# A change to a kernel

A Trainium2 kernel in raw Bass. Each change is traced through the code before it is run; then its result is given, and at the end why.

## The inputs

From the reference program:

~~~python
D_MODEL = 1024
BATCH = 1
SEQ = 256
DEPTH = 1
N_HEADS = 8
HEAD_DIM = 128
ATTN_WIDTH = N_HEADS * HEAD_DIM
ROPE_THETA = 10000.0
IDX_HEADS = 8
IDX_DIM = 64
IDX_TOPK_MAX = 256
Q_BLOCK = 32
SGU_GROUPS = 8
SGU_WIDTH = 1024
SGU_GROUP_DIM = SGU_WIDTH // SGU_GROUPS
CHUNK = 128
N_GROUPS = 4
EXPERTS_PER_GROUP = 8
N_EXPERTS = N_GROUPS * EXPERTS_PER_GROUP
TOP_K_INNER = 2
D_EXPERT = 256
NORM_EPS = 1e-6
SPLIT_SIZES = (ATTN_WIDTH, ATTN_WIDTH, ATTN_WIDTH,
               IDX_HEADS * IDX_DIM, IDX_DIM, IDX_HEADS,
               SGU_WIDTH, SGU_WIDTH,
               D_MODEL, D_MODEL)
D_IN_PROJ = sum(SPLIT_SIZES)
HEAD_DIM_2 = 64
A_HEADS = 4
B_HEADS = 4
C_HEADS = 8
C_KV_HEADS = 2
A_W = A_HEADS * HEAD_DIM_2
B_W = B_HEADS * HEAD_DIM_2
C_QW = C_HEADS * HEAD_DIM_2
C_KVW = C_KV_HEADS * HEAD_DIM_2
N_BRANCH = 3
IN_SIZES = (A_W, A_W, A_W, B_W, B_W, B_W, B_HEADS, C_QW, C_KVW, C_KVW, D_MODEL, D_MODEL, D_MODEL)
IN_COLS = sum(IN_SIZES)
MOBA_BLOCK = 256
def setup_inputs(seed=0):
    out = dict(first_inputs(seed))
    for name, value in second_inputs(seed + 1).items():
        if name != "x":
            out[name + "_2"] = value
    return out
def setup_inputs(seed=0):
    import zlib
    import numpy as np
    out = dict(_drawn_inputs(seed))
    spreads = {}
    factors = {'sgu_norm_g': 2.796,
     'b_router_group': 4.862,
     'b_router_expert': 3.831,
     'ln1_2': 2.712,
     'sinks_2': 5.041,
     'conv_b_2': 3.824,
     'ln2_2': 3.273}
    for name, (base, spread) in spreads.items():
        noise = np.random.default_rng([zlib.crc32(name.encode()), seed]).standard_normal(out[name].shape)
        drawn = base * np.exp(spread * noise) if base else spread * noise
        out[name] = __import__('jax').numpy.asarray(drawn.astype(out[name].dtype))
    for name, factor in factors.items():
        out[name] = (out[name] * factor).astype(out[name].dtype)
    return out
~~~

## The kernel

This version passes the check below. Parts that the changes do not touch are left out, as marked.

~~~python
import numpy as np
import concourse.bass as bass
from concourse import mybir
from contextlib import ExitStack
P = 128
S = 256
NT = S // P
D = 1024
KT = D // P
HEADS = 8
IDX_HEADS = 8
IDX_DIM = 64
# ... lines 13 to 15 left out
EXPERTS = 32
FE = 256
BANK = 512
UNIT = 512
STAGES = 2
QUAD = 4
TOPK_ROUNDS = SELECT // 8
POOL_SPLITS = (("pc", 0),)
CAP = P // QUAD
QUADS = EXPERTS // QUAD
# ... lines 26 to 29 left out
WIDTH = {"kiwi": P, "vvf": 388, "qbkc": 384}
# ... lines 31 to 38 left out
VA0, QB0, FB0, QC0, KC0, VC0, GATE0 = 512, 768, 1536, 1540, 2052, 2180, 2308
C_G1, C_SGU, C_LN1, C_LN2, C_CONVB, C_TAP0, C_TAP1, C_TAP2 = 0, 8, 16, 24, 32, 76, 120, 164
# ... lines 41 to 67 left out
    def unit(name, i, fills, dmas=1):
# ... lines 69 to 155 left out
    units_one = len(units)
    for half in range(2):
        steps.append({"op": "split", "unit": units_one, "half": half})
    for half in range(2):
# ... lines 160 to 239 left out
        after = next(n for n, s in enumerate(steps) if (s.get("kind"), s.get("i")) == behind)
# ... lines 241 to 251 left out
    for half in range(2):
# ... lines 253 to 256 left out
    counts, where = {"pj": 0, "at": 0}, {}
# ... lines 258 to 275 left out
def two_blocks(nc, a, out):
# ... lines 277 to 280 left out
    units, units_one, steps, counts, where = schedule()
    ctx = ExitStack()
    with ctx:
# ... lines 284 to 287 left out
        r32 = mybir.dt.float32r
# ... lines 289 to 292 left out
        def at_kib(name, kib, shape, dt=fp32):
            return nc.alloc_sbuf_tensor_at(name, shape, dt, offset=base + int(kib * KIB))
# ... lines 295 to 304 left out
        x_hi = at_kib("x_hi", 104, [P, KT, S], r32)
        x_lo = at_kib("x_lo", 112, [P, KT, S], r32)
# ... lines 307 to 331 left out
        wide_g = at_kib("wide_g", 0, [P, D])
# ... lines 333 to 362 left out
        forget = [v_tok[:, 0, 640:D], v_tok[:, 1, 640:D], qk[:, 13 * S:13 * S + 384], qk[:, 13 * S + 384:16 * S]]
# ... lines 364 to 366 left out
        vec = at_kib("vec", 204, [P, 216])
        small = at_kib("small", 204.875, [P, 288])
        r_row = at_kib("r_row", 206, [P, S])
        w_forget = at_kib("w_forget", 207.125, [P, KT, HEADS_B])
# ... lines 371 to 379 stand in the diff
            return small[:, used[0] - n:used[0]]
        iota32 = cell(CAP)
# ... lines 382 to 390 left out
        npass_i = cell(1).bitcast(i32)
# ... lines 392 to 406 left out
        spread = qk[:, 512:768]
        xg = [qk[:, c:c + D].rearrange("p (k c) -> p k c", k=KT) for c in (768, 2560)]
        silu_g, act_tok = qk[:, 1792:2048], qk[:, 2048:2304]
        act_feat = qk[:, 2304:2560].rearrange("p (f c) -> p f c", f=2)
        y_slots = [qk[:, c:c + D] for c in (768, 2560)]
# ... lines 412 to 415 left out
        ps = ctx.enter_context(nc.psum_tensor("ps", [P, 8, BANK], fp32))
# ... lines 417 to 419 left out
        first_in, first_hi = [sem("first_in0"), sem("first_in1")], sem("first_hi")
        scat0, left_scat, rstd2_ready = sem("scat0"), sem("left_scat"), sem("rstd2_ready")
# ... lines 422 to 432 left out
        bias_out, bias_in, normf_in, lnf_in, out_done = sem("bias_out"), sem("bias_in"), sem("normf_in"), sem("lnf_in"), sem("out_done")
        pj_full, at_full = sem("pj_full"), sem("at_full")
# ... lines 435 to 440 left out
        xf_act, xf_dve = sem("xf_act"), sem("xf_dve")
# ... lines 442 to 454 left out
        up_last_in, down_last_in = sem("up_last_in"), [sem("down_last_in0"), sem("down_last_in1")]
        pick_ready, gate_pick_ready = sem("pick_ready"), sem("gate_pick_ready")
        gather_a, gather_b, spread_full, spread_ready = sem("gather_a"), sem("gather_b"), sem("spread_full"), sem("spread_ready")
        xg_a, xg_b, up_a, up_full = sem("xg_a"), sem("xg_b"), sem("up_a"), sem("up_full")
        silu_ready, act_ready, act_tr, actf_ready = sem("silu_ready"), sem("act_ready"), sem("act_tr"), sem("actf_ready")
        down_a, down_b, y_a, y_b, scattered = sem("down_a"), sem("down_b"), sem("y_a"), sem("y_b"), sem("scattered")
# ... lines 461 to 478 left out
        def pj_wait_free(eng, n):
            if n >= 4:
                eng.wait_ge(pj_free[n % 4], n // 4)
# ... lines 482 to 495 left out
        def norm_bank(i, b):
            if i == 0:
                return (1, 2, 3, 5)[b]
            at = next(n for n, s in enumerate(steps) if s["op"] == "norm" and s["i"] == i)
            after = next(s for s in steps[at:] if s["op"] in ("pj", "ffn"))
            return (after.get("n", 0) + b) % 4
        def wait_split(eng, n, half=1):
            done = [s for s in steps if s["op"] == "split" and (s["unit"], s["half"]) <= (n, half)]
            pool = sum(s["pool"] for s in done)
            first = 2 if n > 0 else half + 1
            eng.wait_ge(lo_ready, first + len(done) - pool)
            if pool:
                eng.wait_ge(pool_lo_ready, pool)
# ... lines 509 to 518 left out
        def split_pair(n):
            if n < units_one:
                return w_hi[:, n % STAGES, :], w_lo[:, n % STAGES, :]
            return ff_pair(n % STAGES)
# ... lines 523 to 526 left out
        def staged3(n, cols=UNIT):
            return staged(n)[:, 0:KT * cols].rearrange("p (k c) -> p k c", c=cols)
        def parts(pair, cols=UNIT):
            return [w[:, 0:KT * UNIT // cols * cols].rearrange("p (k c) -> p k c", c=cols) for w in pair]
        def first_parts(half):
            ks, cols = slice(half * KT // 2, (half + 1) * KT // 2), WIDTH["vvf"]
            hi, lo = parts(split_pair(units_one), cols)
# ... lines 534 to 565 left out
        def expert_up(p, half, j, last=False):
# ... lines 567 to 577 left out
        def expert_down(p, j, last=False):
            if last:
                return down_last[j]
            if p == 0:
                return moe_down[:, j, :, :]
            return (down_odd_a if j < 2 else down_odd_b)[:, j % 2, :, :]
        def out2(h):
            kind, qt, _, half, _, _ = head2(h)
            return slice(half * HD2, half * HD2 + HD2), {"a": qt, "b": qt - 2, "c": qt - 4}[kind]
        @block.sync
        def _(eng):
            w_in = a["w_in"][0].rearrange("(k p) n -> p k n", p=P)
            w_in2 = a["w_in_2"][0].rearrange("(k p) n -> p k n", p=P)
            wa = a["w_branch_a"][0].rearrange("(k p) n -> p k n", p=P)
            wb = a["w_branch_b"][0].rearrange("(k p) n -> p k n", p=P)
# ... lines 593 to 598 stand in the diff
                if name == "kiwi":
                    eng.dma_start(staged3(n, P), w_in[:, :, KI0:KI0 + P]).then_inc(full, 16)
                elif name in first:
                    c = first[name] + i * UNIT
                    eng.dma_start(staged3(n), w_in[:, :, c:c + UNIT]).then_inc(full, 16)
                elif name in ("wa", "wb", "wo", "wo2"):
# ... lines 605 to 615 stand in the diff
                    eng.dma_start(dst[:, :, 256:384], w_in2[:, :, KC0:KC0 + 128]).then_inc(full, 16)
                elif name == "qka":
                    for half in range(2):
                        ks = slice(half * KT // 2, (half + 1) * KT // 2)
                        eng.dma_start(staged3(n)[:, ks, :], w_in2[:, ks, 0:UNIT]).then_inc((second_in, full)[half], 16)
                elif name == "kbvb":
                    eng.dma_start(staged3(n), w_in2[:, :, 1024:1024 + UNIT]).then_inc(full, 16)
                elif name == "qc":
                    dst = staged(n).rearrange("p (k i j c) -> p k i j c", k=KT, j=2, c=HD2)
                    src = w_in2[:, :, QC0:QC0 + UNIT].rearrange("p k (j i c) -> p k j i c", j=2, c=HD2)
                    for j in range(2):
                        for k in range(KT):
                            eng.dma_start(dst[:, k, :, j, :], src[:, k, j, :, :]).then_inc(full, 16)
                elif name == "g2":
                    c = GATE0 + i * UNIT
                    eng.dma_start(staged3(n), w_in2[:, :, c:c + UNIT]).then_inc(full, 16)
                elif name == "pab":
                    dst = staged(n).rearrange("p (k c) -> p k c", c=D)
                    eng.dma_start(dst[:, 0:2, :], a["w_pa_2"][0].rearrange("(k p) n -> p k n", p=P)).then_inc(full, 16)
                    eng.dma_start(dst[:, 2:4, :], a["w_pb_2"][0].rearrange("(k p) n -> p k n", p=P)).then_inc(full, 16)
                elif name == "pc":
                    dst = staged(n).rearrange("p (k c) -> p k c", c=D)
# ... lines 638 to 666 left out
            w_down = a["w_expert_out"][0].rearrange("e (p f) n -> p e f n", p=P)
            low, high = range(0, 2), range(2, 4)
# ... lines 669 to 686 left out
            def load_rest(it0):
                def next_quad(i, p):
                    eng.wait_ge(up_a, i * 2 + 1 + p + it0)
                    load_up(i * 2 + 2 + p, p, 0)
                    eng.wait_ge(up_full, i * 2 + 1 + p + it0)
# ... lines 692 to 694 left out
                    eng.wait_ge(down_b, i * 2 + 1 + p + it0)
                with eng.Fori(0, QUADS // 2 - 2) as i:
# ... lines 697 to 699 left out
                next_quad(QUADS // 2 - 2, 0)
                load_down(QUADS - 2, 0)
                eng.wait_ge(up_a, QUADS - 2 + it0)
                load_up(QUADS - 2, 0, 1, last=True)
                eng.wait_ge(up_full, QUADS - 2 + it0)
                load_up(QUADS - 1, 1, 0, last=True)
# ... lines 706 to 716 stand in the diff
                if n >= STAGES:
                    wait_split(eng, n - STAGES)
# ... lines 719 to 721 left out
                if (units[n]["name"], units[n]["i"]) == ("v", 1):
                    eng.dma_start(w_forget[:, :, :], w_in2[:, :, FB0:FB0 + HEADS_B]).then_inc(forget_in, 16)
                if (units[n]["name"], units[n]["i"]) == ("ga", 0):
                    eng.wait_ge(rope_parts, 11)
                    eng.wait_ge(at_full, where["score", IDX_HEADS - 1] + 1)
                    load_down(1, 1, range(1, 2))
                if (units[n]["name"], units[n]["i"]) == ("wb", 1):
                    eng.wait_ge(at_full, where["av", HEADS - 1] + 1)
# ... lines 730 to 736 left out
            for half in range(2):
                wait_split(eng, units_one - 2, half)
# ... lines 739 to 741 left out
            for half in range(2):
                wait_split(eng, units_one - 1, half)
                load_up(0, 0, 0, range(2 + half, 3 + half))
            eng.wait_ge(pj_full, units[units_one - 2]["read"])
            load_up(0, 0, 1, low)
            load_down(0, 0, low)
            eng.wait_ge(wo_read, 1)
            load_down(0, 0, high)
            eng.wait_ge(wo_read, 2)
            load_down(1, 1, range(3, 4))
            eng.wait_ge(pj_full, units[units_one - 1]["read"])
            load_up(0, 0, 1, high)
            load_down(1, 1, range(2, 3))
            load_rest(0)
            eng.wait_ge(npass_ready, 1)
# ... lines 757 to 762 stand in the diff
                    eng.wait_ge(down_b, r * QUADS - 1)
                    load_down(0, 0)
                    eng.wait_ge(down_b, r * QUADS)
                    load_up(1, 1, 0)
# ... lines 767 to 773 stand in the diff
                    eng.wait_ge(bias_out, 16)
# ... lines 775 to 784 stand in the diff
                load(n)
            w_up2 = a["w_up_2"][0].rearrange("(k p) (b n) -> b p k n", p=P, b=2)
            w_down2 = a["w_down_2"][0].rearrange("(f p) n -> p f n", p=P)
            def load_ff_up(u, p):
# ... lines 789 to 791 left out
                cols = slice(u * 256, u * 256 + 256) if static else bass.ds(u * 256, 256)
                for b in range(2):
                    dst = ff_stage(p).rearrange("p (k b c) -> p k b c", k=KT, b=2)[:, :, b, :]
                    eng.dma_start(dst, w_up2[b][:, :, cols]).then_inc(ff_up_in[p], 16)
# ... lines 796 to 802 left out
            eng.wait_ge(at_full, where["mt", 3] + 1)
# ... lines 804 to 810 left out
            eng.dma_start(wide_g2, a["ln_f_2"].unsqueeze(0).broadcast_to([P, D])).then_inc(lnf_in, 16)
# ... lines 812 to 824 left out
        def _(eng):
            mm = eng.matmul
            eng.wait_ge(consts_ready, 3)
            def three(out, still, moving, first, last):
# ... lines 829 to 834 stand in the diff
                    coming.pop(0)[1]()
            def by_features(bank, c0, w, c, x=(x_hi, x_lo), f0=0, k0=0, kt=KT):
# ... lines 837 to 841 left out
            def by_tokens(bank, c0, n, t, w, c, x=(x_hi, x_lo), ks=range(KT)):
                for k in ks:
# ... lines 844 to 846 left out
                return last
            def by_rows(bank, w, f, ks):
# ... lines 849 to 855 stand in the diff
            def keys_by_features(bank, w):
                for half in range(2):
                    coming.pop(0)
                for k in range(KT):
                    if k % (KT // 2) == 0:
                        wait_split(eng, 0, k // (KT // 2))
                    eng.wait_ge(xf_act, k + 1)
                    mm(ps[:, bank, 0:S], w[0][:, k, 0:P], x_hi[:, k, :], start=k == 0, stop=False)
                    mm(ps[:, bank, 0:S], w[1][:, k, 0:P], x_hi[:, k, :], start=False, stop=False)
                for k in range(KT):
                    eng.wait_ge(xf_dve, k + 1)
                    last = mm(ps[:, bank, 0:S], w[0][:, k, 0:P], x_lo[:, k, :], start=False, stop=k == KT - 1)
                return last
            def high_parts_first(bank, unit, w):
                for half in range(2):
                    coming.pop(0)
                    eng.wait_ge(hi_ready, hi_count(unit, half))
                    for m in range(2):
                        for k in range(half * KT // 2, (half + 1) * KT // 2):
                            for x in (x_hi, x_lo):
                                mm(ps[:, bank, m * S:(m + 1) * S], w[0][:, k, m * P:(m + 1) * P], x[:, k, :],
                                   start=(m, k) == (0, 0) and x is x_hi, stop=False, skip_group_check=True)
                for half in range(2):
                    wait_split(eng, unit, half)
                    for m in range(2):
                        for k in range(half * KT // 2, (half + 1) * KT // 2):
# ... lines 882 to 890 stand in the diff
                    wait_split(eng, s["unit"])
                elif s["first"] and kind != "qka":
                    for half in range(2):
                        coming.append((half * KT // 2, (lambda half=half: eng.wait_ge(first_hi, half + 1)) if kind == "vvf"
# ... lines 895 to 939 left out
                elif kind in ("wo", "wo2") and i == 0:
                    ahead = 4 if kind == "wo" else 6
                    by_tokens(bank, 0, BANK, 0, w, 0, ks=range(0, ahead))
                    for inner in steps:
                        if inner.get("inside") == (kind, 0):
                            fill_at(inner)
                    last = by_tokens(bank, 0, BANK, 0, w, 0, ks=range(ahead, KT))
# ... lines 947 to 970 stand in the diff
                elif kind == "kbvb":
                    if i == 1:
# ... lines 973 to 986 left out
                last.then_inc(pj_full, 1)
# ... lines 988 to 1133 left out
            def open_banks(t):
                for b in (2 * t, 2 * t + 1):
                    eng.wait_ge(at_free[b], (where["lg", 0] - b) // 4 + 1)
                    mm(ps[:, 4 + b, :], ident[:, :].bitcast(bf16)[:, 0:P], tri[:, :].bitcast(bf16), start=True, stop=True,
                       skip_group_check=True).then_inc(bank_open, 1)
            def route():
                def gather_of(half, t):
                    for kk in range(4):
                        k = 4 * half + kk
                        last = mm(ps[:, half, kk * P:(kk + 1) * P], xs_tok[:, t, k * P:(k + 1) * P],
                                  pick[:, t, :, :].rearrange("p e c -> p (e c)"), start=(t == 0 and kk == 0), stop=(t == 1),
                                  skip_group_check=True)
# ... lines 1146 to 1167 left out
                mm(ps[:, 2, 0:32], tri[:, 0:P], chosen[:, 1, :], start=False, stop=True).then_inc(rank_full, 1)
                for t in range(NT):
                    last = mm(ps[:, 3, 0:32], tri[:, P:S], chosen[:, t, :], start=(t == 0), stop=(t == 1))
                last.then_inc(rank_full, 1)
                eng.wait_ge(pick_ready, 1)
# ... lines 1173 to 1181 stand in the diff
                        eng.wait_ge(xs_ready, t + 1)
                    src = h_tok if i == 2 else xs_tok
                    for k in ks:
                        bank, c = norm_bank(i, k // 2), (k % 2) * S + t * P
                        fills = sum(1 for s in steps[:steps.index(cur)] if s["op"] == "pj" and s["n"] % 4 == bank)
                        if t == 0 and k % 2 == 0 and fills:
                            eng.wait_ge(pj_free[bank], fills)
# ... lines 1189 to 1195 stand in the diff
                eng.wait_ge(y_a, freed)
                eng.wait_ge(y_b, freed)
                for half in range(2):
                    for kk in range(4):
                        k = 4 * half + kk
                        for t in range(NT):
# ... lines 1202 to 1207 stand in the diff
                eng.wait_ge(act_ready, it + 1)
                for half in range(2):
                    if half == 1:
                        if not final:
                            gather(it + 1, it + 1)
                        eng.wait_ge(gate_pick_ready, it + 1)
                        eng.wait_ge(actf_ready, it + 1)
# ... lines 1215 to 1217 left out
                        last.then_inc(spread_full, 1)
                    eng.wait_ge((xg_a, xg_b)[half], it + 1)
                    if half == 0 and not final:
                        eng.wait_ge(moe_in[(0, 4)[p]], it * 32 + (64, 32)[p])
                    elif half == 0:
                        eng.wait_ge(moe_in[1], (r + 1) * (48 * (QUADS - 2) + 64))
# ... lines 1224 to 1227 left out
                    else:
                        eng.wait_ge(moe_in[1], r * (48 * (QUADS - 2) + 64) + (q - p) * 48 + (64, 96)[p])
                        if p == 1:
                            eng.wait_ge(more_in, r * (16 * (QUADS - 2)) + (q - p) * 16 + 32)
                    for kk in range(4):
                        k = 4 * half + kk
                        for j in range(QUAD):
                            last = mm(ps[CAP * j:CAP * (j + 1), 2, :], xg[p][:, k, CAP * j:CAP * (j + 1)],
                                      expert_up(p, half, j, tail)[:, kk, :], start=(k == 0), stop=(k == KT - 1),
                                      skip_group_check=True)
                    last.then_inc((up_a, up_full)[half], 1)
                eng.wait_ge(act_ready, it + 2)
# ... lines 1240 to 1242 left out
                eng.wait_ge(actf_ready, it + 2)
                if not final:
                    eng.wait_ge(xg_b, it + 2)
                if p == 0:
                    eng.wait_ge(moe_in[2], it * 32 + 64)
# ... lines 1248 to 1271 stand in the diff
                eng.wait_ge(spread_ready, it + 1)
                for t in range(NT):
                    for half in range(2):
                        if t == 0:
                            eng.wait_ge((y_a, y_b)[half], it + 2)
# ... lines 1277 to 1283 stand in the diff
                        for p in range(2):
                            quad(r, i * 2 + p, p)
                    eng.wait_ge(npass_ready, 1)
                    eng.reg_load(count, npass_i[0:1, 0:1])
                    quad(r, QUADS - 2, 0, True)
                    quad(r, QUADS - 1, 1, True)
                eng.wait_ge(residual_in, 4)
                count = eng.alloc_register("passes")
# ... lines 1292 to 1297 stand in the diff
                for primed in (ff_conv, ff_down):
                    eng.sem_inc(primed, 1)
# ... lines 1300 to 1303 left out
                def first_up():
                    w = parts(ff_pair(1))
                    eng.wait_ge(ff_lo, 1)
                    wait_read(eng, "at", "ft", 1)
                    for half in range(2):
# ... lines 1309 to 1312 left out
                        for n, m in enumerate((2, 3, 0, 1)):
# ... lines 1314 to 1316 left out
                            for k in range(half * KT // 2, (half + 1) * KT // 2):
                                for b, f in ((0, 0), (0, 1), (1, 0)):
                                    last = mm(ps[:, bank, c0:c0 + S], w[b][:, k, m * P:(m + 1) * P], (f_hi, f_lo)[f][:, k, :],
                                              start=(m % 2, k, b, f) == (0, 0, 0, 0), stop=(k, b) == (KT - 1, 1),
                                              skip_group_check=True)
# ... lines 1322 to 1332 left out
                def down(u, p):
                    eng.wait_ge(ffd_lo, u + 1)
                    eng.wait_ge(ff_act_lo, u + 1)
                    pair = ff_down_pair(u)
                    order = [(m, t, hf) for m in range(2) for t in range(NT) for hf in range(2)]
                    if isinstance(u, int) and u == FFN_UNITS - 1:
                        order = [(m, t, hf) for t in range(NT) for hf in range(2) for m in range(2)]
                    for m, t, hf in order:
                        still = [x[:, p, m, t * P:(t + 1) * P] for x in (act_hi, act_lo)]
                        c = m * D + hf * BANK
                        moving = [x[:, c:c + BANK] for x in pair]
                        for b, f in ((0, 0), (0, 1), (1, 0)):
                            last = mm(ps[:, last_sum(t, hf), :], still[b], moving[f], start=False, stop=False,
                                      skip_group_check=True)
                        if isinstance(u, int) and u == FFN_UNITS - 1 and m == 1:
                            last.then_inc(last_bank, 1)
                    if not isinstance(u, int) or u < FFN_UNITS - 1:
                        last.then_inc(ff_down, 1)
# ... lines 1351 to 1379 left out
        def _(eng):
# ... lines 1381 to 1396 left out
            def norm(i):
                if i == 0:
                    for t in range(NT):
                        squares_of(i, t)
                g0 = (C_G1, None, C_LN1, C_LN2)[i]
                if i == 0:
                    split(0, 0)
# ... lines 1404 to 1413 stand in the diff
                if n == units_one + 1:
                    eng.wait_ge(*((second_in, 16), (loaded[u["stage"]], u["loaded"]))[half])
                if half == 0:
                    if n != units_one + 1:
                        eng.wait_ge(loaded[u["stage"]], u["loaded"])
                    if n >= STAGES:
                        eng.wait_ge(pj_full, units[n - STAGES]["read"])
                cols = slice(half * u["size"] // 2, (half + 1) * u["size"] // 2)
                act(split_pair(n)[0][:, cols], staged(n)[:, cols], ACT.Copy).then_inc(hi_ready, 1)
            def split_first(half):
                eng.wait_ge(first_in[half], 16 * 2)
                if half == 0:
                    eng.wait_ge(forget_in, 16)
                for hi, _, src in first_parts(half):
                    last = act(hi, src, ACT.Copy)
                last.then_inc(first_hi, 1)
            def split_tiles(hi, src, f):
                act(hi[:, f:f + 2, :], src[:, f:f + 2, :], ACT.Copy).then_inc(act_split, 1)
            def evac_pj(s):
# ... lines 1433 to 1452 left out
                elif kind == "g2":
                    dst = (su_tok, sv_tok, ga_tok)[i // 4]
# ... lines 1455 to 1570 left out
            def moe():
# ... lines 1572 to 1586 left out
                passes = eng.value_load(npass_i[0:1, 0:1], min_val=1, max_val=S // CAP)
# ... lines 1588 to 1595 left out
            def ff_split_up(u, p, halves=range(2)):
# ... lines 1597 to 1601 left out
                for half in halves:
                    cols = slice(half * KT * UNIT // 2, (half + 1) * KT * UNIT // 2)
# ... lines 1604 to 1651 left out
            for s in steps:
                if s["op"] == "split":
                    if s["unit"] not in (units_one, units_one + 1):
                        split(s["unit"], s["half"])
                    elif s["unit"] == units_one and s["half"] == 0:
                        split_first(0)
# ... lines 1658 to 1662 left out
                    else:
                        ff_split_up(1, 1)
# ... lines 1665 to 1671 stand in the diff
                elif s["op"] == "trig":
                    trig()
# ... lines 1674 to 1693 left out
        def _(eng):
            tt, ts, stt = eng.tensor_tensor, eng.tensor_scalar, eng.scalar_tensor_tensor
# ... lines 1696 to 1716 left out
            def norm(i):
                if i != 2:
                    for t in range(0 if i == 0 else 1, NT):
                        norm_tile(i, t)
                if i == 3:
                    return
                g0 = (C_G1, None, C_LN1, C_LN2)[i]
                if i == 0:
# ... lines 1725 to 1738 stand in the diff
                if n == units_one:
                    eng.wait_ge(first_hi, half + 1)
                else:
                    eng.wait_ge(hi_ready, hi_count(n, half))
                if n == units_one:
                    for hi, lo, src in first_parts(half):
                        last = tt(lo, src, hi.bitcast(fp32), ALU.subtract)
                    last.then_inc(lo_ready, 1)
                    return
                hi, lo = split_pair(n)
                tt(lo[:, cols], staged(n)[:, cols], hi[:, cols].bitcast(fp32), ALU.subtract).then_inc(lo_ready, 1)
            splits = [0]
            def split_tiles(lo, src, hi, f):
                splits[0] += 1
                eng.wait_ge(act_split, splits[0])
                tt(lo[:, f:f + 2, :], src[:, f:f + 2, :], hi[:, f:f + 2, :].bitcast(fp32), ALU.subtract).then_inc(dve_split, 1)
            def ff_split_up(u, p, halves=range(2)):
                for half in halves:
                    eng.wait_ge(ff_hi, u * 2 + half + 1)
                    cols = slice(half * KT * UNIT // 2, (half + 1) * KT * UNIT // 2)
                    hi, lo = ff_pair(1 - p)
# ... lines 1760 to 2083 left out
            def sgunorm():
# ... lines 2085 to 2100 left out
                for t in range(NT):
                    ts(sv_tok[:, t, :], sv_tok[:, t, :], mv[:, t, 0:1], rstd[:, t:t + 1], ALU.subtract, ALU.mult).then_inc(sgu_normed, 1)
            def moe():
                def gathered(it, q, p):
                    eng.wait_ge(gate_pick_ready, it)
                    for t in range(NT):
                        last = pick_slots(t, q)
# ... lines 2108 to 2118 stand in the diff
                            gathered(it0 + i * 2 + p + 1, i * 2 + p + 1, 1 - p)
# ... lines 2120 to 2144 stand in the diff
                    hi, lo = ff_down_pair(u)
                    tt(lo, ff_down_stage(p), hi.bitcast(fp32), ALU.subtract).then_inc(ffd_lo, 1)
                def unit(u, p):
                    eng.wait_ge(ff_up, u + 1)
                    for b in range(2):
                        wide = ps[:, 2 * p + b, :].rearrange("p (m t) -> p m t", m=2)
                        tt(wide, wide, r_row[:, :].unsqueeze(1).broadcast_to([P, 2, S]), ALU.mult).then_inc(ff_scaled, 1)
# ... lines 2152 to 2172 left out
                    tt(flat(act_lo), silu_ff[:, p, :], flat(act_hi).bitcast(fp32), ALU.subtract).then_inc(ff_act_lo, 1)
# ... lines 2174 to 2179 left out
                    unit(i * 2, 0)
                    unit(i * 2 + 1, 1)
# ... lines 2182 to 2188 stand in the diff
                    tt(h_tok[:, b // 2, cols], ps[:, last_sum(b // 2, b % 2), :], wide_g2[:, cols], ALU.mult).then_inc(scaled, 1)
                    if b % 2 == 1:
                        last_norm(b // 2)
            def between_norm():
# ... lines 2193 to 2197 left out
                step(ts(ms, ms, 1.0 / D, EPS, ALU.mult, ALU.add))
# ... lines 2199 to 2395 left out
~~~

## The check

Each version is built for the chip and then run in the instruction-level simulator with its race detector on. The run must end, and the outputs must be finite and agree with the reference within bounds. A version can fail by a data race, a semaphore race, a deadlock, NaN or inf, wrong values, a read of memory that it has not written, or a refusal by the build. The simulator fills memory that was never written with NaN and refuses most reads of bytes that still belong to an earlier tile.

## Change 1, to the kernel above

~~~diff
--- before.py
+++ after.py
@@ -371,9 +371,11 @@
         first_stage = at_kib("first_stage", 80, [P, KT * UNIT])
         stage2 = at_kib("stage2", 32, [P, STAGES, KT * UNIT])
         w_odd = at_kib("w_odd", 0, [P, STAGES, KT * UNIT], r32)
-        raw_hi = at_kib("raw_hi", 144, [P, KT, S], r32)
-        raw_lo = at_kib("raw_lo", 152, [P, KT, S], r32)
+        raw_hi = [at_kib(f"raw_hi{n}", kib, [P, KT // 2, S], r32) for n, kib in enumerate((176, 144))]
+        raw_lo = [at_kib(f"raw_lo{n}", kib, [P, KT // 2, S], r32) for n, kib in enumerate((180, 148))]
         used = [0]
+        def raw(x, k):
+            return x[k // (KT // 2)][:, k % (KT // 2), :]
         def cell(n):
             used[0] += n
             assert used[0] <= 288
@@ -593,6 +595,11 @@
             wo = a["w_out"][0].rearrange("(k p) n -> p k n", p=P)
             wo2 = a["w_o_2"][0].rearrange("(k p) n -> p k n", p=P)
             first = {"qi": QI0, "q": Q0, "k": K0, "v": V0, "su": SU0, "sv": SV0, "ga": GA0, "gb": GB0}
+            def load_first(half):
+                dst = staged3(units_one, WIDTH["vvf"])
+                ks = slice(half * KT // 2, (half + 1) * KT // 2)
+                eng.dma_start(dst[:, ks, 0:256], w_in2[:, ks, VA0:VA0 + 256]).then_inc(first_in[half], 16)
+                eng.dma_start(dst[:, ks, 256:384], w_in2[:, ks, VC0:VC0 + 128]).then_inc(first_in[half], 16)
             def load(n):
                 u = units[n]
                 name, i, full = u["name"], u["i"], loaded[u["stage"]]
@@ -605,11 +612,7 @@
                     w = {"wa": wa, "wb": wb, "wo": wo, "wo2": wo2}[name]
                     eng.dma_start(staged3(n), w[:, :, i * UNIT:(i + 1) * UNIT]).then_inc(full, 16)
                 elif name == "vvf":
-                    dst = staged3(n, WIDTH[name])
-                    for half in range(2):
-                        ks = slice(half * KT // 2, (half + 1) * KT // 2)
-                        eng.dma_start(dst[:, ks, 0:256], w_in2[:, ks, VA0:VA0 + 256]).then_inc(first_in[half], 16)
-                        eng.dma_start(dst[:, ks, 256:384], w_in2[:, ks, VC0:VC0 + 128]).then_inc(first_in[half], 16)
+                    load_first(1)
                 elif name == "qbkc":
                     dst = staged3(n, WIDTH[name])
                     eng.dma_start(dst[:, :, 0:256], w_in2[:, :, QB0:QB0 + 256]).then_inc(full, 16)
@@ -706,11 +709,15 @@
                 eng.wait_ge(down_b, QUADS - 2 + it0)
                 load_up(QUADS - 1, 1, 1, last=True)
                 eng.wait_ge(up_full, QUADS - 1 + it0)
-                for half in range(2):
-                    for j in range(QUAD):
-                        cols = slice(half * BANK, (half + 1) * BANK)
-                        e = QUADS * QUAD - QUAD + j
-                        eng.dma_start(expert_down(1, j, True)[:, :, cols], w_down[:, e, :, cols]).then_inc(down_last_in[half], 16)
+                load_last(0)
+            def load_last(half):
+                for j in range(QUAD):
+                    cols = slice(half * BANK, (half + 1) * BANK)
+                    e = QUADS * QUAD - QUAD + j
+                    eng.dma_start(expert_down(1, j, True)[:, :, cols], w_down[:, e, :, cols]).then_inc(down_last_in[half], 16)
+            def load_gain(half):
+                cols = slice(half * BANK, (half + 1) * BANK)
+                eng.dma_start(wide_g[:, cols], a["norm_f_g"][cols].unsqueeze(0).broadcast_to([P, BANK])).then_inc((normf_in, lnf_in)[half], 16)
             for n in range(units_one):
                 if n == STAGES:
                     row_loads()
@@ -757,6 +764,7 @@
             passes = eng.value_load(npass_i[0:1, 0:1], min_val=1, max_val=S // CAP)
             with eng.If(passes > 1):
                 with eng.Fori(1, passes) as r:
+                    load_last(1)
                     eng.wait_ge(up_a, r * QUADS)
                     load_up(0, 0, 0)
                     load_up(0, 0, 1)
@@ -767,7 +775,11 @@
                     load_down(1, 1)
                     load_up(1, 1, 1, low)
                     load_rest(r * QUADS)
-            eng.dma_start(wide_g[:, :], a["norm_f_g"].unsqueeze(0).broadcast_to([P, D])).then_inc(normf_in, 16)
+            load_gain(0)
+            eng.wait_ge(y_b, passes * QUADS)
+            load_first(0)
+            load_last(1)
+            load_gain(1)
             for n in range(units_one, len(units)):
                 if n == units_one + STAGES + 1:
                     eng.wait_ge(down_b, passes * QUADS)
@@ -775,10 +787,7 @@
                     for p in range(0, P, COPIES):
                         skewed = bass.AP(bias_rows.tensor, P - 1 - p, [[SKEW - 1, COPIES], [COPIES * SKEW, 12], [1, S]])
                         eng.dma_start(bias2[p:p + COPIES], skewed).then_inc(bias_in, 16)
-                if n == units_one:
-                    eng.wait_ge(y_b, passes * QUADS)
-                    eng.wait_ge(up_full, passes * QUADS)
-                elif n == units_one + 1:
+                if n == units_one + 1:
                     eng.wait_ge(up_a, passes * QUADS)
                 elif n > units_one + STAGES:
                     wait_split(eng, n - STAGES)
@@ -829,6 +838,8 @@
                 mm(out, still[0], moving[0], start=first, stop=False)
                 mm(out, still[0], moving[1], start=False, stop=False)
                 return mm(out, still[1], moving[0], start=False, stop=last)
+            raw_bank = [(where["vvf", t]) % 4 for t in range(NT)]
+            raw_pair = parts(split_pair(units_one), WIDTH["vvf"])
             coming = []
             def wait_coming(k):
                 while coming and coming[0][0] <= k:
@@ -849,7 +860,7 @@
                 for m in range(2):
                     for k in ks:
                         for b, x in ((0, raw_hi), (0, raw_lo), (1, raw_hi)):
-                            last = mm(ps[:, bank, m * S:(m + 1) * S], w[b][:, k, (2 * f + m) * P:(2 * f + m + 1) * P], x[:, k, :],
+                            last = mm(ps[:, bank, m * S:(m + 1) * S], w[b][:, k, (2 * f + m) * P:(2 * f + m + 1) * P], raw(x, k),
                                       start=(m, k, b) == (0, 0, 0) and x is raw_hi, stop=(k, b) == (KT - 1, 1),
                                       skip_group_check=True)
                 return last
@@ -882,9 +893,7 @@
                             last = mm(ps[:, bank, m * S:(m + 1) * S], w[1][:, k, m * P:(m + 1) * P], x_hi[:, k, :],
                                       start=False, stop=k == KT - 1, skip_group_check=True)
                 return last
-            first_tile = 0
             def fill_pj(s):
-                nonlocal first_tile
                 n, kind, i = s["n"], s["kind"], s["i"]
                 bank = n % 4
                 if s["first"] and kind in ("pab", "pc"):
@@ -947,24 +956,22 @@
                 elif kind in ("wo", "wo2"):
                     last = by_tokens(bank, 0, BANK, i % 2, w, 0)
                 elif kind == "vvf":
+                    low, high = range(KT // 2), range(KT // 2, KT)
                     if i == 0:
-                        first_tile = bank
+                        pj_wait_free(eng, n + 1)
+                        passes = eng.value_load(npass_i[0:1, 0:1], min_val=1, max_val=S // CAP)
+                        raw_by_high(0, 0, low)
+                        last_down(passes)
+                        raw_by_high(0, 1, low[0:2])
+                        last_scatter(passes)
+                        raw_by_high(0, 1, low[2:4])
+                        raw_by_low(0, 0)
+                        norm(2, 1)
                         return
-                    for half in range(2):
-                        ks = range(half * KT // 2, (half + 1) * KT // 2)
-                        for t, b in enumerate((first_tile, bank)):
-                            for k in ks:
-                                wait_coming(k)
-                                for x in (raw_hi, raw_lo):
-                                    mm(ps[:, b, 0:388], x[:, k, t * P:(t + 1) * P], w[0][:, k, 0:388],
-                                       start=k == 0 and x is raw_hi, stop=False)
-                        wait_split(eng, s["unit"], half)
-                        for t, b in enumerate((first_tile, bank)):
-                            for k in ks:
-                                last = mm(ps[:, b, 0:388], raw_hi[:, k, t * P:(t + 1) * P], w[1][:, k, 0:388],
-                                          start=False, stop=k == KT - 1)
-                            if (t, half) == (0, 1):
-                                last.then_inc(pj_full, 1)
+                    for t in range(NT):
+                        raw_by_high(1, t, high)
+                    raw_by_low(1, 0).then_inc(pj_full, 1)
+                    last = raw_by_low(1, 1)
                 elif kind == "qbkc":
                     for m in range(2 if i == 0 else 1):
                         last = by_features(bank, m * S, w, (2 * i + m) * P)
@@ -1173,9 +1180,9 @@
                 eng.wait_ge(routed_xs, 2)
                 for half in range(2):
                     gather_of(half, 1).then_inc((gather_a, gather_b)[half], 1)
-            def norm(i):
-                halves = [range(0, KT // 2), range(KT // 2, KT)] if i == 2 else [range(KT)]
-                for t, ks in [(t, ks) for ks in halves for t in range(NT)]:
+            def norm(i, half=0):
+                ks = range(half * KT // 2, (half + 1) * KT // 2) if i == 2 else range(KT)
+                for t in range(NT):
                     if i == 2:
                         eng.wait_ge(scaled, 2 * (ks.start // (KT // 2)) + t + 1)
                     else:
@@ -1189,7 +1196,9 @@
                         last = eng.transpose(ps[:, bank, c:c + P], src[:, t, k * P:(k + 1) * P], ident[:, :])
                         if t == NT - 1 and k % 2 == 1:
                             last.then_inc(norm_tr, 1)
-                for k in range(KT if i != 0 else 0):
+                    if (i, half, t) == (2, 1, 1):
+                        raw_by_low(0, 1)
+                for k in ks if i != 0 else ():
                     coming.append((k, lambda k=k: eng.wait_ge(xf_dve, KT * (0, None, 1, 2)[i] + max(k, 1) + 1)))
             def gather(it, freed):
                 eng.wait_ge(pick_ready, it + 1)
@@ -1202,6 +1211,36 @@
                             last = mm(ps[:, half, kk * P:(kk + 1) * P], xs_tok[:, t, k * P:(k + 1) * P],
                                       pick[:, t, :, :].rearrange("p e c -> p (e c)"), start=(t == 0), stop=(t == 1))
                     last.then_inc((gather_a, gather_b)[half], 1)
+            def down_half(p, half, final):
+                for f in range(2):
+                    for j in range(QUAD):
+                        last = mm(ps[CAP * j:CAP * (j + 1), half, :], act_feat[:, f, CAP * j:CAP * (j + 1)],
+                                  expert_down(p, j, final)[:, f, half * BANK:(half + 1) * BANK], start=(f == 0), stop=(f == 1),
+                                  skip_group_check=True)
+                last.then_inc((down_a, down_b)[half], 1)
+            def scatter_half(p, t, half):
+                return mm(ps[:, 4 + 2 * t + half, :], spread[:, t * P:(t + 1) * P],
+                          y_slots[p][:, half * BANK:(half + 1) * BANK], start=False, stop=False,
+                          skip_group_check=True)
+            def last_down(passes):
+                eng.wait_ge(down_last_in[1], passes * 64)
+                down_half(1, 1, True)
+            def last_scatter(passes):
+                eng.wait_ge(y_b, passes * QUADS + 1)
+                for t in range(NT):
+                    scatter_half(1, t, 1).then_inc((scat0, scattered)[t], 1)
+            def raw_by_high(half, t, ks):
+                for k in ks:
+                    wait_coming(k)
+                    for x in (raw_hi, raw_lo):
+                        mm(ps[:, raw_bank[t], 0:388], raw(x, k)[:, t * P:(t + 1) * P], raw_pair[0][:, k, 0:388],
+                           start=k == 0 and x is raw_hi, stop=False)
+            def raw_by_low(half, t):
+                wait_split(eng, units_one, half)
+                for k in range(half * KT // 2, (half + 1) * KT // 2):
+                    last = mm(ps[:, raw_bank[t], 0:388], raw(raw_hi, k)[:, t * P:(t + 1) * P], raw_pair[1][:, k, 0:388],
+                              start=False, stop=k == KT - 1)
+                return last
             def quad(r, q, p, tail=False):
                 it = r * QUADS + q
                 final = tail and p == 1
@@ -1248,24 +1287,16 @@
                 elif not final:
                     eng.wait_ge(moe_in[3], r * (32 * (QUADS - 2)) + q * 32 + 32)
                 def down(half):
-                    for f in range(2):
-                        for j in range(QUAD):
-                            last = mm(ps[CAP * j:CAP * (j + 1), half, :], act_feat[:, f, CAP * j:CAP * (j + 1)],
-                                      expert_down(p, j, final)[:, f, half * BANK:(half + 1) * BANK], start=(f == 0), stop=(f == 1),
-                                      skip_group_check=True)
-                    last.then_inc((down_a, down_b)[half], 1)
+                    down_half(p, half, final)
                 def scatter(t, half):
-                    return mm(ps[:, 4 + 2 * t + half, :], spread[:, t * P:(t + 1) * P],
-                              y_slots[p][:, half * BANK:(half + 1) * BANK], start=False, stop=False,
-                              skip_group_check=True)
+                    return scatter_half(p, t, half)
                 if final:
                     eng.wait_ge(spread_ready, it + 1)
-                    for half in range(2):
-                        eng.wait_ge(down_last_in[half], r * 64 + 64)
-                        down(half)
-                        eng.wait_ge((y_a, y_b)[half], it + 2)
-                        for t in range(NT):
-                            scatter(t, half).then_inc((scat0, scattered)[t] if half == 1 else left_scat, 1)
+                    eng.wait_ge(down_last_in[0], r * 64 + 64)
+                    down(0)
+                    eng.wait_ge(y_a, it + 2)
+                    for t in range(NT):
+                        scatter(t, 0).then_inc(left_scat, 1)
                     return
                 for half in range(2):
                     down(half)
@@ -1277,7 +1308,7 @@
                         last = scatter(t, half)
                     last.then_inc((scat0, scattered)[t], 1)
             def moe():
-                for primed in (y_a, y_b, act_ready, actf_ready, spread_full, scattered):
+                for primed in (y_a, y_b, act_ready, actf_ready, spread_full, scattered, left_scat):
                     eng.sem_inc(primed, 1)
                 def quads(r, count):
                     with eng.Fori(0, QUADS // 2 - 1) as i:
@@ -1292,6 +1323,8 @@
                 eng.reg_mov(count, 1)
                 with eng.Fori(0, count) as r:
                     with eng.If(r > 0):
+                        last_down(r)
+                        last_scatter(r)
                         gather(r * QUADS, r * QUADS + 1)
                     quads(r, count)
             def ffn():
@@ -1404,10 +1437,12 @@
                     split(0, 1)
                     eng.wait_ge(vec_ready, 1)
                 for b in range(4):
+                    if (i, b) == (2, 2):
+                        split_first(1)
                     eng.wait_ge(norm_tr, 4 * (0, None, 1, 2)[i] + b + 1)
                     for m in range(2):
                         k = 2 * b + m
-                        act((raw_hi if i == 2 else x_hi)[:, k, :], ps[:, norm_bank(i, b), m * S:(m + 1) * S], ACT.Copy,
+                        act(raw(raw_hi, k) if i == 2 else x_hi[:, k, :], ps[:, norm_bank(i, b), m * S:(m + 1) * S], ACT.Copy,
                             scale=vec[:, g0 + k:g0 + k + 1]).then_inc(xf_act, 1)
             def split(n, half):
                 u = units[n]
@@ -1665,7 +1700,6 @@
                 elif s["op"] == "norm" and s["i"] != 3:
                     norm(s["i"])
                     if s["i"] == 2:
-                        split_first(1)
                         split(units_one + 1, 0)
                         split(units_one + 1, 1)
                         between(0)
@@ -1725,14 +1759,21 @@
                     first_vector()
                     split(0, 0)
                     split(0, 1)
+                if i == 2:
+                    raw_low_parts(1)
+                    split(units_one, 1)
+                    return
                 for k in range(KT):
                     if k % 2 == 0:
                         eng.wait_ge(xf_act, KT * (0, None, 1, 2)[i] + k + 2)
-                    hi, lo = (raw_hi, raw_lo) if i == 2 else (x_hi, x_lo)
-                    stt(lo[:, k, :], ps[:, norm_bank(i, k // 2), (k % 2) * S:(k % 2 + 1) * S], vec[:, g0 + k:g0 + k + 1],
-                        hi[:, k, :].bitcast(fp32), ALU.mult, ALU.subtract).then_inc(xf_dve, 1)
-                if i == 2:
-                    split(units_one, 1)
+                    stt(x_lo[:, k, :], ps[:, norm_bank(i, k // 2), (k % 2) * S:(k % 2 + 1) * S], vec[:, g0 + k:g0 + k + 1],
+                        x_hi[:, k, :].bitcast(fp32), ALU.mult, ALU.subtract).then_inc(xf_dve, 1)
+            def raw_low_parts(half):
+                for k in range(half * KT // 2, (half + 1) * KT // 2):
+                    if k % 2 == 0:
+                        eng.wait_ge(xf_act, KT + k + 2)
+                    stt(raw(raw_lo, k), ps[:, norm_bank(2, k // 2), (k % 2) * S:(k % 2 + 1) * S], vec[:, C_LN1 + k:C_LN1 + k + 1],
+                        raw(raw_hi, k).bitcast(fp32), ALU.mult, ALU.subtract).then_inc(xf_dve, 1)
             def split(n, half):
                 u = units[n]
                 cols = slice(half * u["size"] // 2, (half + 1) * u["size"] // 2)
@@ -2108,11 +2149,14 @@
                     last.then_inc(pick_ready, 1)
                     copy_gathered(it, p)
                     pick_gates(it, q)
-                def products(it, p):
+                def second_half(done, p):
+                    eng.wait_ge(down_b, done)
+                    eng.tensor_copy(y_slots[p][:, BANK:2 * BANK], ps[:, 1, :]).then_inc(y_b, 1)
+                def products(it, p, last=False):
                     eng.wait_ge(silu_ready, it + 1)
                     tt(act_tok, silu_g, ps[:, 2, S:2 * S], ALU.mult).then_inc(act_ready, 1)
-                    eng.wait_ge(down_b, it + 1)
-                    eng.tensor_copy(y_slots[p][:, BANK:2 * BANK], ps[:, 1, :]).then_inc(y_b, 1)
+                    if not last:
+                        second_half(it + 1, p)
                 def quads(it0):
                     with eng.Fori(0, QUADS // 2 - 1) as i:
                         for p in range(2):
@@ -2120,25 +2164,29 @@
                             products(it0 + i * 2 + p, p)
                     gathered(it0 + QUADS - 1, QUADS - 1, 1)
                     products(it0 + QUADS - 2, 0)
-                    products(it0 + QUADS - 1, 1)
+                    products(it0 + QUADS - 1, 1, True)
                 quads(0)
                 passes = eng.value_load(npass_i[0:1, 0:1], min_val=1, max_val=S // CAP)
                 with eng.If(passes > 1):
                     with eng.Fori(1, passes) as r:
+                        second_half(r * QUADS, 1)
                         flat = rank.rearrange("p t e -> p (t e)")
                         ts(flat, flat, float(CAP), None, ALU.subtract).then_inc(pos_updated, 1)
                         eng.wait_ge(pos_updated, r)
                         gathered(r * QUADS, 0, 0)
                         quads(r * QUADS)
-                eng.wait_ge(normf_in, 16)
                 for hf in range(2):
                     half = slice(hf * BANK, (hf + 1) * BANK)
+                    if hf == 1:
+                        second_half(passes * QUADS, 1)
+                    eng.wait_ge((normf_in, lnf_in)[hf], 16)
                     eng.wait_ge(*((left_scat, passes * NT), (scat0, passes * QUADS))[hf])
                     tt(h_tok[:, 0, half], ps[:, 4 + hf, :], wide_g[:, half], ALU.mult).then_inc(scaled, 1)
-                    if hf == 1:
-                        eng.wait_ge(scattered, passes * QUADS + 1)
+                    eng.wait_ge(*((left_scat, passes * NT + 1), (scattered, passes * QUADS + 1))[hf])
                     eng.wait_ge(scaled, 2 * hf + 1)
                     tt(h_tok[:, 1, half], ps[:, 6 + hf, :], wide_g[:, half], ALU.mult).then_inc(scaled, 1)
+                    if hf == 0:
+                        raw_low_parts(0)
             def ffn():
                 def split_down(u, p):
                     eng.wait_ge(ffd_hi, u + 1)
@@ -2182,7 +2230,7 @@
                 unit(FFN_UNITS - 3, 0)
                 unit(FFN_UNITS - 2, 1)
                 unit(FFN_UNITS - 1, 0)
-                eng.wait_ge(lnf_in, 16)
+                eng.wait_ge(lnf_in, 32)
                 for b in range(4):
                     eng.wait_ge(last_squares, b + 1)
                     cols = slice(b % 2 * BANK, (b % 2 + 1) * BANK)
~~~

### Trace

1. Hunks in order.
 - `raw_hi`/`raw_lo` become two pieces each: half 0 at 176/180 KiB, half 1 at 144/148 KiB.
 - `load_first(half)` is split out for `first_stage`; `load("vvf")` sends only half 1.
 - `load_last(half)` and `load_gain(half)` are new (`down_last_in`, `normf_in`, `lnf_in`).
 - In the pass loop, `load_last(1)` leads each later pass. After it come gain 0, the `y_b` wait, first 0, last 1, gain 1. The `up_full` wait at `units_one` goes.
 - PE: `vvf` 0 now issues matmuls, the last down, the last scatter and `norm(2, 1)`. `left_scat` is primed.
 - ACT: `split_first(1)` sits before b=2 of norm 2.
 - DVE: `second_half` and `raw_low_parts` are new; the final `wide_g` multiply is interleaved with them.
 - `lnf_in` is later awaited at 32.

2. Raw pieces. Each is [128, 4, 256] fp32r, 4 KiB per partition: 176-180, 180-184, 144-148, 148-152. None meets another. `raw(x, k)` maps k=3 to piece 0 row 3 and k=4 to piece 1 row 0. Writers are `act(raw(raw_hi, k) ...)` and `stt(raw(raw_lo, k) ...)`, readers `raw_by_high`, `raw_by_low`, `by_rows` and that `stt`, which also reads `raw_hi`, all through `raw`. Who else holds 176-184 while the last quad runs is in lines left out.

3. `down_last_in[1]`. Each pass issues four DMAs of 16, so 64. For three passes: pass 0's load comes at the head of r=1, pass 1's at the head of r=2, and pass 2's after the loop. `last_down(1)` waits 64, `last_down(2)` 128, the final one 192. Could a load overwrite weights still to be read? The next pass's load follows `load_rest`, whose last wait is that pass's `up_full` at QUADS-1, and PE issued `last_down(r)` before that pass's first gather. Matmuls complete in program order, so the old half has been read.

4. `down_b` and `y_b`. With passes=1: DVE copies seven second halves in `quads`, `last=True` skips the eighth, and PE primed 1, so `y_b` reaches 8 = `passes * QUADS`. Sync passes and sends first 0 and last 1. PE issues `last_down(1)`, taking `down_b` to 8. DVE's `second_half(8, 1)` makes `y_b` 9, which `last_scatter` awaits. With a second pass, `second_half(r * QUADS, 1)` is first in DVE's loop and `last_down(r)` first in PE's, so both sides meet before `gather`.

5. `left_scat`. The prime gives 1 and each pass adds 2. For one pass DVE waits 2 (after t=0) and then 3 (after t=1). For three passes: 6 and 7, from 1+4+1 and 1+4+2. It reads bank 4 while PE may write bank 6, which are different banks. For half 1, `scat0` at 8 and `scattered` at 9 match their counts. Closed.

6. Is there a cycle at the end? PE: norm(2,0) needs `scaled` 1 and 2, given by DVE hf=0. DVE then runs `raw_low_parts(0)`, waiting `xf_act` 10 and 12. ACT reaches b=0,1 after `split_first(0)`, whose DMA needs only `y_b` 8. PE `raw_by_high(0,0)` needs `xf_dve` 10 to 12 and `first_hi` 1; both come. `last_down` then releases DVE's `second_half`, then `last_scatter` releases scaled 3 and 4. PE waits for the low split of half 0 only after `last_scatter`. `norm(2,1)` then feeds ACT b=2, after `split_first(1)`, whose DMA has no wait behind PE. No cycle shows.

7. `coming`. norm(2,0) adds k=0..3 and the first fill adds keys 0 and 4 for `first_hi`. Appended order alone would place key 0 behind k=3. The same append behind 0..7 existed before; any reordering lies in the left-out lines after it. After k=3 only key 4 remains, and norm(2,1) appends 4..7, so `raw_by_high(1, 0, high)` pops `first_hi` 2 and k=4 before its first matmul.

8. Banks. `norm_bank(2,b)` is (n+b)%4; with `after` the vvf fill, raw banks are b=0 and b=1. The matmul at k=0 waits `xf_dve` 10, so both k=0,1 reads of that bank are over, ACT's included because DVE waited `xf_act`. Bank of t=1 is touched after k=3's wait. Could bank 1, used by `last_down`, be a raw bank? n comes from the left-out schedule; no printed number makes it one. Half 1 transposes wait `scaled` 3, after DVE's bank 1 copy and after `y_a` was awaited, so the last quad's copies out of banks 0 and 1 are over by then.

9. Accumulation. t=0 starts at k=0 with `raw_hi`; the low product for half 0, then half 1 high, then low with stop at k=7. The order `raw_by_high(0,1,low[0:2])`, scatter, `low[2:4]` interleaves banks but no second start hits one bank; scatter writes 5 and 7. `raw_by_low(0,1)` precedes half 1. Each product appears exactly once. `pj_full` gets two increments, as before.

10. The removed `up_full` wait at `passes * QUADS`. Does `first_stage` (80-96 KiB) hold weights of the last up? `y_b` at 8 orders the up and down matmuls through quad 6, and not quad 7's up. The up and down addresses are left out. The next unit keeps its own `up_a` wait, which `up_full` made redundant before, so the removed wait reads as either pacing or protection. The split writes are safe from the last up in any case: ACT has finished `y_a` of quad 7, behind that up on PE. Against `down_last` half 1, `split_first(1)` has no wait; `ff_pair` is left out too.

11. `lnf_in`. Gain 1 gives 16, awaited by DVE at hf=1. The `wide_g2` DMA is issued only after `at_full` of `mt` 3, far downstream of DVE's output, so it cannot meet the first wait. Then 32 is exact. Gain halves cover columns 0-511 and 512-1023, each loaded before its multiply.

12. Weighing. Counts, order and arithmetic close on the printed lines. The riskiest new access is the early vvf load without `up_full`; `eng.wait_ge(y_b, passes * QUADS)` stands before it and nothing printed places last-up weights in `first_stage`. The early writes at 176 KiB and the second first-split are the other residual risks. The forecast is a pass, with a data race as the alternative.

Verdict before the run: it passes the check (chance of passing: 69 in 100).

### Result

The version passed the check. It also gave the right result on a Trainium2 chip.

## Why change 1 passed

A near version failed with a semaphore race:

~~~text
SemaphoreRace: DVE (I-8373) waits for semaphore $144 normf_in >= 16, which can be met by SP (I-676) (incremented it to 16) and also by SP (I-689) (incremented it to 32): on hardware the wait may pass after either.
~~~

From that version to this one:

~~~diff
--- before.py
+++ after.py
@@ -718,5 +718,5 @@
             def load_gain(half):
                 cols = slice(half * BANK, (half + 1) * BANK)
-                eng.dma_start(wide_g[:, cols], a["norm_f_g"][cols].unsqueeze(0).broadcast_to([P, BANK])).then_inc(normf_in, 16)
+                eng.dma_start(wide_g[:, cols], a["norm_f_g"][cols].unsqueeze(0).broadcast_to([P, BANK])).then_inc((normf_in, lnf_in)[half], 16)
             for n in range(units_one):
                 if n == STAGES:
@@ -777,5 +777,5 @@
                     load_rest(r * QUADS)
             load_gain(0)
-            eng.wait_ge(down_b, passes * QUADS - 1)
+            eng.wait_ge(y_b, passes * QUADS)
             load_first(0)
             load_last(1)
@@ -1309,5 +1309,5 @@
                     last.then_inc((scat0, scattered)[t], 1)
             def moe():
-                for primed in (y_a, y_b, act_ready, actf_ready, spread_full, scattered):
+                for primed in (y_a, y_b, act_ready, actf_ready, spread_full, scattered, left_scat):
                     eng.sem_inc(primed, 1)
                 def quads(r, count):
@@ -2180,8 +2180,8 @@
                     if hf == 1:
                         second_half(passes * QUADS, 1)
-                    eng.wait_ge(normf_in, 16 * (hf + 1))
-                    eng.wait_ge(*((left_scat, passes * NT - 1), (scat0, passes * QUADS))[hf])
+                    eng.wait_ge((normf_in, lnf_in)[hf], 16)
+                    eng.wait_ge(*((left_scat, passes * NT), (scat0, passes * QUADS))[hf])
                     tt(h_tok[:, 0, half], ps[:, 4 + hf, :], wide_g[:, half], ALU.mult).then_inc(scaled, 1)
-                    eng.wait_ge(*((left_scat, passes * NT), (scattered, passes * QUADS + 1))[hf])
+                    eng.wait_ge(*((left_scat, passes * NT + 1), (scattered, passes * QUADS + 1))[hf])
                     eng.wait_ge(scaled, 2 * hf + 1)
                     tt(h_tok[:, 1, half], ps[:, 6 + hf, :], wide_g[:, half], ALU.mult).then_inc(scaled, 1)
@@ -2231,5 +2231,5 @@
                 unit(FFN_UNITS - 2, 1)
                 unit(FFN_UNITS - 1, 0)
-                eng.wait_ge(lnf_in, 16)
+                eng.wait_ge(lnf_in, 32)
                 for b in range(4):
                     eng.wait_ge(last_squares, b + 1)
~~~

The easiest place to break is the pair of half loads of `wide_g`. SP issues `load_gain(0)` and `load_gain(1)`, and DVE's first multiply may use only the columns that have landed. In the near version both DMAs incremented `normf_in`. The message says that the wait `normf_in >= 16` could be met by SP (I-676), which raised it to 16, or by SP (I-689), which raised it to 32. The `down_b` wait between the two loads did not put the second behind DVE's wait, nor behind the first DMA's completion.

Here `then_inc((normf_in, lnf_in)[half], 16)` gives each half its own semaphore, and DVE waits `(normf_in, lnf_in)[hf]` at 16. The later `wide_g2` DMA also adds 16 to `lnf_in`. It is issued after `eng.wait_ge(at_full, where["mt", 3] + 1)`, downstream of DVE's first `lnf_in` wait, so its own consumer can ask for 32.

The rule is in the message and in the Trainium skill's page on DMA. Up to 16 engines complete independently, so two DMAs in flight on one semaphore can fill a count before the first has landed. The `y_b` wait and the `left_scat` prime also differ between the versions, but the message does not name them.

The trace in hindsight. The forecast was right. Step 11 decided it: gain 1 brings `lnf_in` to 16, and the `wide_g2` DMA brings it to 32 only far downstream. It did not say that `normf_in` now has a single 16, nor that one semaphore shared by the two unordered gain loads would be ambiguous. Recounted: `y_b` reaches 8 from the prime and seven copies, then 9. `left_scat` is awaited at 2 and 3 for one pass. Steps 2, 7, 8 and 10 rested on left-out lines: the owners of 176-184 KiB, the order of `coming`, the raw banks, and where the last up weights lie. The pass settles those doubts for the run made. Later passes of the loop are settled only if the input takes them, which no printed line shows.

To carry over. When one DMA is split into two that feed separate waits, check that each increment a wait does not count is ordered after that wait or after the increments that it counts. If one semaphore is borrowed from a later load, check that this load is issued after the earlier wait, or after the increments that wait counted, and that its own wait is raised.
